# A change to a kernel

A Trainium2 kernel in raw Bass. Each change is traced through the code before it is run; then its result is given, and at the end why.

## The inputs

From the reference program:

~~~python
D_MODEL = 1024
BATCH = 1
SEQ = 512
DEPTH = 2
CHUNK = 64
D_FF = 2816
FFN_RES = 0.5
D_CONV = D_MODEL // 2
CONV_A_WIDTH = 31
N_HEADS_B = 8
HEAD_DIM = 64
D_ATTN = N_HEADS_B * HEAD_DIM
Q_BLOCK = 128
CONV_C_WIDTH = 3
D_SHORT = D_MODEL
N_EVEN = (DEPTH + 1) // 2
N_ODD = DEPTH // 2
D_IN_EVEN = 2 * D_CONV + 3 * D_ATTN + N_HEADS_B
D_IN_ODD = 3 * D_SHORT
EPS = 1e-6
kernel_name = "hybrid_conformer_fox_shortconv_trunk"
_drawn_inputs = setup_inputs
def setup_inputs(seed: int = 0) -> dict:
    key = jax.random.key(seed)
    ks = iter(jax.random.split(key, 32))
    f32 = jnp.float32
    def nrm(shape, fan_in):
        return jax.random.normal(next(ks), shape, f32) * (fan_in ** -0.5)
    def gain(shape):
        return 1.0 + 0.02 * jax.random.normal(next(ks), shape, f32)
    return {
        "x": jax.random.normal(next(ks), (BATCH, SEQ, D_MODEL), f32),
        "ffn1_norm": gain((DEPTH, D_MODEL)),
        "ffn1_w_gate": nrm((DEPTH, D_MODEL, D_FF), D_MODEL),
        "ffn1_w_up": nrm((DEPTH, D_MODEL, D_FF), D_MODEL),
        "ffn1_w_down": nrm((DEPTH, D_FF, D_MODEL), D_FF),
        "mix_norm": gain((DEPTH, D_MODEL)),
        "ffn2_norm": gain((DEPTH, D_MODEL)),
        "ffn2_w_gate": nrm((DEPTH, D_MODEL, D_FF), D_MODEL),
        "ffn2_w_up": nrm((DEPTH, D_MODEL, D_FF), D_MODEL),
        "ffn2_w_down": nrm((DEPTH, D_FF, D_MODEL), D_FF),
        "ev_w_in": nrm((N_EVEN, D_MODEL, D_IN_EVEN), D_MODEL),
        "ev_b_f": jax.random.uniform(next(ks), (N_EVEN, N_HEADS_B), f32, 1.0, 5.0),
        "ev_conv_w": nrm((N_EVEN, CONV_A_WIDTH, D_CONV), CONV_A_WIDTH),
        "ev_conv_b": 0.01 * jax.random.normal(next(ks), (N_EVEN, D_CONV), f32),
        "ev_conv_norm": gain((N_EVEN, D_CONV)),
        "ev_q_norm": gain((N_EVEN, HEAD_DIM)),
        "ev_k_norm": gain((N_EVEN, HEAD_DIM)),
        "ev_w_out": nrm((N_EVEN, D_CONV + D_ATTN, D_MODEL), D_CONV + D_ATTN),
        "od_w_in": nrm((N_ODD, D_MODEL, D_IN_ODD), D_MODEL),
        "od_conv_w": nrm((N_ODD, CONV_C_WIDTH, D_SHORT), CONV_C_WIDTH),
        "od_w_out": nrm((N_ODD, D_SHORT, D_MODEL), D_SHORT),
    }
def setup_inputs(seed=0):
    import zlib
    import numpy as np
    out = dict(_drawn_inputs(seed))
    spreads = {}
    factors = {'ffn1_norm': 3.495,
     'ffn2_norm': 4.824,
     'ev_conv_b': 5.274,
     'ev_conv_norm': 4.657,
     'ev_q_norm': 8.0,
     'ev_k_norm': 8.0}
    for name, (base, spread) in spreads.items():
        noise = np.random.default_rng([zlib.crc32(name.encode()), seed]).standard_normal(out[name].shape)
        drawn = base * np.exp(spread * noise) if base else spread * noise
        out[name] = __import__('jax').numpy.asarray(drawn.astype(out[name].dtype))
    for name, factor in factors.items():
        out[name] = (out[name] * factor).astype(out[name].dtype)
    return out
~~~

## The kernel

This version passes the check below. Parts that the changes do not touch are left out, as marked.

~~~python
import math
from contextlib import ExitStack
import concourse.bass as bass
from concourse import mybir
P = 128
BANKS = 8
EPS = 1e-6
MASKED = -1.0e30
class Phase:
    def __init__(self, kind, units, row_tiles, **more):
        self.kind, self.units, self.row_tiles = kind, units, row_tiles
        self.groups = units // 4
        self.norm = more.get("norm")
        self.next_norm = more.get("next_norm")
        self.gate = more.get("gate")
        self.source = more.get("source")
        self.weights = more.get("weights")
        self.factor = more.get("factor", 1.0)
        self.next = None
def plan(phases):
    unit = pair = gate_act = h = 0
    for n, ph in enumerate(phases):
# ... lines 23 to 33 left out
def trunk(nc, t_in, out):
    f32, f32r = mybir.dt.float32, mybir.dt.float32r
    ACT, ALU, AX = mybir.ActivationFunctionType, mybir.AluOpType, mybir.AxisListType
    x_in = t_in["x"]
    _, S, D = x_in.shape
    FF = t_in["ffn1_w_gate"].shape[2]
    CONV = t_in["ev_conv_w"].shape[2]
    TAPS = t_in["ev_conv_w"].shape[1]
    TAPS_C = t_in["od_conv_w"].shape[1]
    HEADS = t_in["ev_b_f"].shape[1]
    HD = t_in["ev_q_norm"].shape[1]
    ATT = HEADS * HD
    KD, KF, TB = D // P, FF // P, S // P
    CB, AB = CONV // P, ATT // P
    HALF = KF // 2
    QK = 2 * AB
    w = {k: v[0] if v.shape[0] == 1 else v for k, v in t_in.items() if k.startswith(("ev_w", "od_w"))}
    def swiglu(name, layer, norm, next_norm):
        return [
            Phase("pair", 2 * KF, KD, norm=norm, gate="silu",
                  weights=(t_in[name + "_w_gate"][layer], 0, t_in[name + "_w_up"][layer], 0)),
            Phase("resid", 2 * KD, HALF, next_norm=next_norm, source="h", factor=0.5,
                  weights=t_in[name + "_w_down"][layer]),
        ]
# ... lines 58 to 71 left out
    A_GATE, QKP, VP, A_OUT = phases[2], phases[3], phases[4], phases[5]
    LAST = phases[-1]
    TOTAL = LAST.unit0 + LAST.units
    base = -(-nc.sbuf_base // 64) * 64
    end = [base]
    def room(nbytes):
        at = end[0]
        end[0] += -(-nbytes // 32) * 32
        return at
    def at(name, shape, dt, offset):
        return nc.alloc_sbuf_tensor_at(name, shape, dt, offset=offset)
    def own(name, shape, dt=f32):
        return at(name, shape, dt, room(4 * math.prod(shape[1:])))
    ROW = 4 * S
    SLOT = P * HALF
    x = own("x", [P, KD, S])
    XG = room(2 * KD * ROW)
    xg_hi, xg_lo = at("xg_hi", [P, KD, S], f32r, XG), at("xg_lo", [P, KD, S], f32r, XG + KD * ROW)
    H = room(2 * KF * ROW)
# ... lines 91 to 94 left out
    GATE, ACTED, SCALED, HID = room(2 * ROW), room(2 * ROW), room(ROW), room(ROW)
# ... lines 96 to 102 left out
    WIDE = 2 * P
    ident, ones = own("ident", [P, P]), own("ones", [P, P])
    ident_r, mask_r = own("ident_r", [P, P], f32r), own("mask_r", [P, P + WIDE], f32r)
    GAINS = 6 * KD
    GAIN_COL = [(n % 3 * 2 + n // 3) * KD for n in range(6)]
    FIRST = 2 * KD
    V_CB, V_CN, V_OD = GAINS, GAINS + CB, GAINS + 2 * CB
    V_Q = V_OD + TAPS_C * KD
    NVEC = V_Q + 2
    vec = own("vec", [P, NVEC])
    conv_w = own("conv_w", [P, TAPS * CB])
    qk_gain = own("qk_gain", [P, 2])
    head_sel = own("head_sel", [P, QK, 2 * HEADS])
# ... lines 116 to 124 left out
    vec_rows = at("vec_rows", [NVEC - FIRST, P], f32, H + TB * D * 4 + 4 * P)
    conv_rows = at("conv_rows", [TAPS * CB, P], f32, H + TB * D * 4 + 8 * P)
    q_hi, q_lo = at("q_hi", [P, AB, S], f32r, H), at("q_lo", [P, AB, S], f32r, H + AB * ROW)
    k_hi, k_lo = at("k_hi", [P, AB, S], f32r, H + 2 * AB * ROW), at("k_lo", [P, AB, S], f32r, H + 3 * AB * ROW)
    VAT = H + 4 * AB * ROW
    v_hi, v_lo = at("v_hi", [P, TB, ATT], f32r, VAT), at("v_lo", [P, TB, ATT], f32r, VAT + TB * ATT * 4)
    wf_hi, wf_lo = at("wf_hi", [P, KD, P], f32r, VAT), at("wf_lo", [P, KD, P], f32r, VAT + KD * P * 4)
    CAT = VAT + 2 * TB * ATT * 4
# ... lines 133 to 135 left out
    AIN = CAT + 2 * KD * ROW
    a_in = at("a_in", [P, CB, S], f32, AIN)
    assert AIN + CB * ROW <= H + 2 * KF * ROW
    a_mean, a_root = at("a_mean", [P, S], f32, ACTED), at("a_root", [P, S], f32, ACTED + ROW)
    a_rough, a_corr = at("a_rough", [P, S], f32, SCALED), at("a_corr", [P, S], f32, HID)
    a_nrm = at("a_nrm", [P, 2, S], f32, ACTED)
    a_act = [at(f"a_act{b}", [P, S], f32, off)
             for b, off in enumerate((SCALED, HID, AIN + 2 * ROW, AIN + 3 * ROW))]
    assert HID == SCALED + ROW
    NORM_AT = H + (AB + 2) * ROW
    h_rough, h_corr = at("h_rough", [2 * HEADS, S], f32, NORM_AT), at("h_corr", [2 * HEADS, S], f32, NORM_AT + ROW)
    h_mean, h_root = (at(name, [2 * HEADS, S], f32, H + (2 * AB + 2 + n) * ROW)
                      for n, name in enumerate(("h_mean", "h_root")))
    head_rstd = at("head_rstd", [2 * HEADS, S], f32, H + (4 * AB - 1) * ROW)
    head_fan = at("head_fan", [2 * HEADS, QK, P], f32, SCALED)
    qk_nrm = at("qk_nrm", [P, 2, S], f32, ACTED)
    lf = [at(f"lf{i}", [HEADS, S], f32, H + (AB + i) * ROW) for i in range(4)]
    NPROD = 4
    tap_prod = at("tap_prod", [P, NPROD, S], f32, CAT + CB * ROW)
    CP = P
    row_sel = at("row_sel", [CP, HEADS, P], f32r, GATE)
    cum_r, ncum_r = at("cum_r", [CP, S], f32r, AIN), at("ncum_r", [CP, S], f32r, AIN + ROW)
    NPR = 4
    probs = at("probs", [P, NPR, S], f32, CAT + KD * ROW)
    pt_hi = [at(f"pt_hi{i}", [P, TB, S], f32r, XG + 2 * i * TB * ROW) for i in range(2)]
    pt_lo = [at(f"pt_lo{i}", [P, TB, S], f32r, XG + (2 * i + 1) * TB * ROW) for i in range(2)]
    y_hi, y_lo = at("y_hi", [P, KD, S], f32r, H), at("y_lo", [P, KD, S], f32r, H + KD * ROW)
    c_in = at("c_in", [P, KD, S], f32, H + 2 * KD * ROW)
    c_out = at("c_out", [P, KD, S], f32, H + 3 * KD * ROW)
    fin = at("fin", [P, 2, S], f32, XG)
    out_rows = at("out_rows", [P, 2, TB, P], f32, XG + 2 * ROW)
    assert end[0] <= nc.sbuf_top, (end[0], nc.sbuf_top)
    DVE_TILES, ACT_TILES = list(range(1, CB - 1)), [0, CB - 1]
    TAPS_A, TAPS_QK = [0, 7, 9, 7], [3, 5, 5, 5, 4, 0, 5, 3]
    TAPS_LEFT = TAPS * len(DVE_TILES) - sum(TAPS_A) - sum(TAPS_QK)
    ACT_TAPS_A, ACT_TAPS_QK = [0, 6, 7, 7], [3, 1, 4, 4, 4, 4, 4, 4]
    ACT_TAPS_V = TAPS * len(ACT_TILES) - sum(ACT_TAPS_A) - sum(ACT_TAPS_QK)
    SCALE_LAG, TURN_LAG = 2, 4
    PV_LAG, OUT_LAG = TURN_LAG + 1, TURN_LAG + 1 + TB
    Q_ORDER = [3, 0, 2, 1]
    STEPS = HEADS * TB + OUT_LAG
    TAPS_T = [3] * (TAPS_LEFT // 3) + [TAPS_LEFT % 3]
    NEXT_SPLIT = 16
    A_SUM = len(TAPS_T) + 2
    A_ROOT = A_SUM + 1
    A_SCALE = A_ROOT + TB
    A_NRM = [A_SCALE + n for n in (3, 4, 6, 7)]
    A_SILU = [A_NRM[1] + 1, A_NRM[3] + 1]
    HEAD_ORDER = [half * AB + j for j in range(AB) for half in range(2)]
    CUM_AT = 6
    V_FANS = [(0, 2), (0, 3), (2, 1), (2, 3), (3, 1), (3, 3)]
    SRC = {"h": (h_hi, h_lo), "cat": (cat_hi, cat_lo), "y": (y_hi, y_lo)}
    def raws(ap):
        return ap.bitcast(f32)
    with ExitStack() as ctx:
        bank = [ctx.enter_context(nc.psum_tensor(f"bank{i}", [P, S], f32)) for i in range(BANKS)]
        def sem(name):
            return ctx.enter_context(nc.semaphore(name))
        x_arrived = [sem(f"x_arrived{i}") for i in range(4)]
        first_arrived, first_turned, first_ready = sem("first_arrived"), sem("first_turned"), sem("first_ready")
        tap_made, tap_added = sem("tap_made"), sem("tap_added")
        vec_arrived, conv_arrived, wf_arrived = sem("vec_arrived"), sem("conv_arrived"), sem("wf_arrived")
        w_arrived = [sem(f"w_arrived{i}") for i in range(4)]
# ... lines 199 to 220 left out
        qk_out, qk_sq, qk_sum = sem("qk_out"), sem("qk_sq"), sem("qk_sum")
        qk_mean, qk_root, qk_rstd, qk_fanned = sem("qk_mean"), sem("qk_root"), sem("qk_rstd"), sem("qk_fanned")
        qk_scaled, qkhi_ready, qklo_ready = sem("qk_scaled"), sem("qkhi_ready"), sem("qklo_ready")
        vhi_ready, vlo_ready = sem("vhi_ready"), sem("vlo_ready")
# ... lines 225 to 238 left out
        def unit_view(ph, tensor, slot):
            if ph.kind == "v":
                return tensor[:, slot, 0:2 * ATT].rearrange("p (k n) -> p k n", k=2)
            return tensor[:, slot, 0:ph.row_tiles * P].rearrange("p (k n) -> p k n", k=ph.row_tiles)
        @block.sync
        def _(sp):
# ... lines 245 to 267 left out
            QD = D // len(x_arrived)
# ... lines 269 to 283 left out
        def _(pool):
# ... lines 285 to 301 left out
            def add_squares(norm):
                if norm:
                    pool.wait_ge(ssq_done, norm)
                    pool.memset(sq_sum[:, :], 0.0).then_inc(sq_cleared, 1)
                pool.wait_ge(sq_cleared, norm + 1)
                with pool.Fori(0, KD // 2) as g:
                    for half in range(2):
                        pool.wait_ge(sq_ready, g * 2 + (KD * norm + half + 1))
                        pool.tensor_tensor(sq_sum[:, :], sq_sum[:, :], sq[:, half, :], ALU.add)\
                            .then_inc(sq_added, 1)
                        pool.wait_ge(sq_added, g * 2 + (KD * norm + half + 1))
            pool_taps = [0]
            def add_taps(n):
                for m in range(pool_taps[0], min(pool_taps[0] + n, TAPS * len(ACT_TILES))):
                    b, shift = ACT_TILES[m // TAPS], m % TAPS
                    if shift == 0:
                        continue
                    p = m - m // TAPS - 1
                    pool.wait_ge(tap_made, m + 1)
                    if p:
                        pool.wait_ge(tap_added, p)
                    pool.tensor_tensor(conv[:, b, shift:S], conv[:, b, shift:S], tap_prod[:, p % NPROD, 0:S - shift],
                                       ALU.add).then_inc(tap_added, 1)
                pool_taps[0] += n
            def gates(ph):
                pool.wait_ge(rstd_ready, ph.norm + 1)
                n = ph.units // 2
                def one(f, par):
                    src = gate if ph.gate == "none" else acted
                    if ph.gate == "none":
                        pool.wait_ge(gate_scaled, f + (ph.pair0 + 1))
                    else:
                        pool.wait_ge(gate_acted, f + (ph.act0 + 1))
                    if not isinstance(f, int) or ph.pair0 + f > 0:
                        pool.wait_ge(pair_out, f + ph.pair0)
                    pool.tensor_tensor(scaled[:, :], src[:, par, :], rstd[:, :], ALU.mult).then_inc(gate_ready, 1)
                one(0, 0)
                one(1, 1)
                if ph is A_GATE:
                    add_taps(ACT_TAPS_A[1])
                    for f in range(2, n):
                        one(f, f % 2)
                        add_taps(ACT_TAPS_A[f])
                    return
                with pool.Fori(1, n // 2) as g:
                    for par in range(2):
                        one(g * 2 + par, par)
            for ph in phases:
# ... lines 350 to 362 left out
                if ph is A_GATE:
                    pool.wait_ge(pair_out, ph.pair0 + CB)
                    pool.memset(head_fan[:, :, :], 0.0).then_inc(fan_ready, 1)
                    pool.wait_ge(fan_ready, 1)
                    view = head_fan[:, :, :].rearrange("r t (a c) -> r t a c", a=2)
                    pool.affine_select(out=view, in_=view, compare_op=ALU.not_equal, fill=1.0, base=0,
                                       pattern=[[-2, QK], [-1, 2], [0, HD]], channel_multiplier=1)\
# ... lines 370 to 378 left out
                                           channel_multiplier=1).then_inc(rsel_ready if off == CP - 32 else rsel_step, 1)
                    for n in range(QK):
                        add_taps(ACT_TAPS_QK[n])
                        if n == CUM_AT - 1:
                            pool.wait_ge(conv_done, 1)
                            pool.memset(raws(cum_r[:, :]), 0.0).then_inc(cum_cleared, 1)
                            pool.memset(raws(ncum_r[:, :]), 0.0).then_inc(cum_cleared, 1)
                if ph is VP:
                    add_taps(ACT_TAPS_V)
                    pool.wait_ge(unit_done, ph.unit0 + ph.units)
                    for pt in pt_hi + pt_lo:
                        pool.memset(raws(pt[:, TB - 1, S - WIDE:S - P]), 0.0).then_inc(pt_cleared, 1)
                    pool.wait_ge(ssq_done, 2)
                    for b in range(1, CB):
                        pool.wait_ge(a_sq, b + 1)
                        if b > 1:
                            pool.wait_ge(a_added, b - 1)
                        first = sq[:, 0, :] if b == 1 else sq_sum[:, :]
                        pool.tensor_tensor(sq_sum[:, :], first, sq[:, b % 2, :], ALU.add).then_inc(a_added, 1)
                if ph.kind == "resid" and ph.next_norm is not None:
                    if ph is A_OUT:
                        pool.wait_ge(a_sum, 1)
                    add_squares(ph.next_norm)
        @block.scalar
        def _(act):
# ... lines 404 to 423 left out
            def split_hi(ph, g, u):
                if u >= 4 and isinstance(g, int) and g == ph.groups - 1:
                    ph, g, u = ph.next, 0, u - 4
                    if ph is None:
                        return
                n = ph.row_tiles * P
                i = ph.unit0 + u if not isinstance(g, int) else ph.unit0 + u + 4 * g
                if isinstance(g, int):
                    act.wait_ge(w_arrived[u % 4], 16 * (i // 4 + 1))
                    if i >= 2:
                        act.wait_ge(unit_done, i - 1)
                else:
                    act.wait_ge(w_arrived[u % 4], g * 16 + 16 * (i // 4 + 1))
                    act.wait_ge(unit_done, g * 4 + (i - 1))
                act.activation(w_hi[:, u % 2, 0:n], raw[:, u % 4, 0:n], ACT.Copy).then_inc(whi_ready, 1)
            def new_x(j, half, norm):
                act.wait_ge(x_new, j + (KD * norm + 1))
                if not isinstance(j, int) or KD * norm + j >= 2:
                    act.wait_ge(sq_added, j + (KD * norm - 1))
                one = bass.ds(j, 1)
                act.activation(xg_hi[:, one, :], x[:, one, :], ACT.Copy, scale=vec[:, bass.ds(j + GAIN_COL[norm], 1)])\
                    .then_inc(xhi_ready, 1)
                act.activation(sq[:, half:half + 1, :], x[:, one, :], ACT.Square).then_inc(sq_ready, 1)
            def norm_root(ready, n, mean, out_root, done):
                act.wait_ge(ready, n)
                act.activation(out_root, mean, ACT.Sqrt).then_inc(done, 1)
# ... lines 450 to 477 left out
            def run_groups(ph, group):
                peeled = 2 if ph is LAST else 1
                for g in range(min(peeled, ph.groups)):
                    group(g)
                if ph.groups - 1 > peeled:
                    with act.Fori(peeled, ph.groups - 1) as g:
                        group(g)
                if ph.groups > peeled:
                    group(ph.groups - 1)
            def resid(ph):
                per_tile = 2 if ph.row_tiles == HALF else 1
                def group(g):
                    for u in range(4):
                        split_hi(ph, g, u + 2)
                        if u % per_tile == per_tile - 1 and ph.next_norm is not None:
                            j = g * (4 // per_tile) + u // per_tile
                            new_x(j, (u // per_tile) % 2, ph.next_norm)
                        if ph is LAST and u % 2 == 1:
                            send(g * 2 + u // 2 - 1, 1 - u // 2)
# ... lines 497 to 515 left out
            act_taps = [0]
            def conv_taps(n):
                for m in range(act_taps[0], min(act_taps[0] + n, TAPS * len(ACT_TILES))):
                    b, shift = ACT_TILES[m // TAPS], m % TAPS
                    k = TAPS - 1 - shift
                    wk = conv_w[:, k * CB + b:k * CB + b + 1]
                    if shift == 0:
                        act.wait_ge(pair_out, A_GATE.pair0 + b + 1)
                        act.activation(conv[:, b, :], a_in[:, b, :], ACT.Identity, scale=wk,
                                       bias=vec[:, V_CB + b:V_CB + b + 1]).then_inc(tap_made, 1)
                        continue
                    p = m - m // TAPS - 1
                    if p >= NPROD:
                        act.wait_ge(tap_added, p - NPROD + 1)
                    act.activation(tap_prod[:, p % NPROD, 0:S - shift], a_in[:, b, 0:S - shift], ACT.Copy,
                                   scale=wk).then_inc(tap_made, 1)
                act_taps[0] += n
            def qk_high(n):
                t = HEAD_ORDER[n]
                dst = q_hi if t < AB else k_hi
                act.wait_ge(qk_scaled, n + 1)
                act.activation(dst[:, t % AB, :], qk_nrm[:, n % 2, :], ACT.Copy,
                               scale=qk_gain[:, t // AB:t // AB + 1]).then_inc(qkhi_ready, 1)
            def norm_squares(b, n):
                if n >= 2:
                    act.wait_ge(a_added, 1)
                act.activation(sq[:, n % 2, :], conv[:, b, :], ACT.Square).then_inc(a_sq, 1)
            def conv_silu(b):
                act.wait_ge(a_scaled, b + 1)
                act.activation(a_act[b][:, :], a_nrm[:, b % 2, :], ACT.Silu,
                               scale=vec[:, V_CN + b:V_CN + b + 1]).then_inc(a_acted, 1)
                act.wait_ge(a_acted, b + 1)
                act.activation(cat_hi[:, b, :], a_act[b][:, :], ACT.Copy).then_inc(ahi_ready, 1)
            def attention(ph):
                for t in range(STEPS):
                    if NEXT_SPLIT <= t < NEXT_SPLIT + 2:
                        split_hi(ph, 0, 4 + t - NEXT_SPLIT)
                    if t < HEADS * TB:
                        n = (Q_ORDER[t % TB] + 1) * P
                        act.wait_ge(max_ready, t + 1)
                        if t >= NPR:
                            act.wait_ge(probs_turned, t - NPR + 1)
                        act.activation(probs[:, t % NPR, 0:n], bank[t % 3][:, 0:n], ACT.Exp,
                                       bias=neg_max[:, t:t + 1], accum_out=row_sum[:, t:t + 1]).then_inc(exp_done, 1)
                    if 0 <= t - TURN_LAG < HEADS * TB:
                        tt = t - TURN_LAG
                        h, qb = tt // TB, Q_ORDER[tt % TB]
                        act.wait_ge(probs_turned, tt + 1)
                        if h >= 2:
                            act.wait_ge(pv_done, h - 1)
                        act.activation(pt_hi[h % 2][:, 0:qb + 1, qb * P:(qb + 1) * P],
                                       bank[4 + tt % 2][:, 0:(qb + 1) * P].rearrange("p (k q) -> p k q", q=P),
                                       ACT.Copy).then_inc(pthi_ready, 1)
                    if t >= TB - 1 + OUT_LAG and (t - (TB - 1) - OUT_LAG) % TB == 0:
                        h = (t - (TB - 1) - OUT_LAG) // TB
                        p0 = (h % 2) * HD
                        act.wait_ge(pv_done, h + 1)
                        act.activation(cat_hi[p0:p0 + HD, CB + h // 2, :], bank[6 + h % 2][p0:p0 + HD, :], ACT.Copy)\
                            .then_inc(ohi_ready, 1)
                    if t == 0:
                        act.wait_ge(tap_added, TAPS - 1)
                        norm_squares(0, 0)
                        act.wait_ge(conv_done, 1)
                        norm_squares(1, 1)
                    if t == len(TAPS_T):
                        act.wait_ge(conv_done, 2)
                        norm_squares(2, 2)
                    if t == A_SUM - 1:
                        act.wait_ge(tap_added, 2 * (TAPS - 1))
                        norm_squares(3, 3)
                    if t == A_ROOT:
                        norm_root(am_ready, 1, a_mean[:, :], a_root[:, :], ar_ready)
                    if t in A_SILU:
                        for b in range(CB // 2):
                            conv_silu(A_SILU.index(t) * (CB // 2) + b)
            act.wait_ge(consts_ready, 3)
            act.activation(ident_r[:, :], ident[:, :], ACT.Copy).then_inc(identr_ready, 1)
# ... lines 593 to 600 left out
            for ph in phases:
# ... lines 602 to 610 left out
                elif ph.kind == "qk":
# ... lines 612 to 615 left out
                    for i in range(ph.units):
                        if i == AB + 1:
                            norm_root(qk_mean, 1, h_mean[:, :], h_root[:, :], qk_root)
                        split_hi(ph, i // 4, i % 4 + 2)
                        act.wait_ge(qk_out, i + 1)
# ... lines 621 to 625 left out
                            act.activation(lf[2][:, :], lf[1][:, :], ACT.Exp, scale=-1.0).then_inc(lf_exp, 1)
                            act.wait_ge(lf_exp, 1)
                            act.activation(lf[3][:, :], lf[2][:, :], ACT.Ln, bias=1.0).then_inc(lf_log, 1)
                        if i == CUM_AT:
                            act.wait_ge(cum_ready, 1)
                            act.wait_ge(cum_cleared, 2)
                            for r in range(0, CP, HD):
                                act.activation(cum_r[r:r + HEADS, :], cum[:, :], ACT.Copy).then_inc(cumhi_ready, 1)
                                act.activation(ncum_r[r:r + HEADS, :], cum[:, :], ACT.Copy, scale=-1.0)\
                                    .then_inc(cumhi_ready, 1)
                        conv_taps(ACT_TAPS_QK[i])
                elif ph.kind == "v":
                    act.wait_ge(qgain_ready, 2)
                    qk_high(0)
                    qk_high(1)
                    norm_root(qk_mean, 2, h_mean[:, :], h_root[:, :], qk_root)
                    split_hi(ph, 0, 2)
                    qk_high(2)
                    qk_high(3)
                    conv_taps(ACT_TAPS_V // 2)
                    split_hi(ph, 0, 3)
                    conv_taps(ACT_TAPS_V - ACT_TAPS_V // 2)
                    for n in range(AB, QK - 1):
                        qk_high(n)
                    act.wait_ge(unit_done, ph.unit0 + ph.units)
                    act.wait_ge(col_ready, 1)
                    for tb in range(TB):
                        act.activation(v_hi[:, tb, :], bank[tb][:, :], ACT.Copy, scale=rstd_col[:, tb:tb + 1])\
                            .then_inc(vhi_ready, 1)
                    qk_high(QK - 1)
                    attention(ph)
        @block.vector
        def _(dve):
            links = [0]
            def link(instruction):
                links[0] += 1
                instruction.then_inc(step, 1)
                dve.wait_ge(step, links[0])
            def run_groups(ph, group):
                group(0)
                if ph.groups > 2:
                    with dve.Fori(1, ph.groups - 1) as g:
                        group(g)
                if ph.groups > 1:
                    group(ph.groups - 1)
            def split_lo(ph, g, u):
                if u >= 4 and isinstance(g, int) and g == ph.groups - 1:
                    ph, g, u = ph.next, 0, u - 4
                    if ph is None:
                        return
                n = ph.row_tiles * P
                dve.wait_ge(whi_ready, g * 4 + (ph.unit0 + u + 1))
                dve.tensor_tensor(w_lo[:, u % 2, 0:n], raw[:, u % 4, 0:n], raws(w_hi[:, u % 2, 0:n]), ALU.subtract)\
                    .then_inc(wlo_ready, 1)
            def xg_low(j, norm):
                dve.wait_ge(xhi_ready, j + (KD * norm + 1))
                one = bass.ds(j, 1)
                dve.scalar_tensor_tensor(xg_lo[:, one, :], x[:, one, :], vec[:, bass.ds(j + GAIN_COL[norm], 1)],
                                         raws(xg_hi[:, one, :]), ALU.mult, ALU.subtract).then_inc(xlo_ready, 1)
            def invert(mean, rough_, corr_, out_):
                link(dve.tensor_tensor(corr_, rough_, rough_, ALU.mult))
                link(dve.scalar_tensor_tensor(corr_, corr_, -0.5, mean, ALU.mult, ALU.mult))
                return dve.scalar_tensor_tensor(out_, corr_, 1.5, rough_, ALU.add, ALU.mult)
            taps = [0]
            def conv_taps(n):
                for _ in range(n):
                    b, k = DVE_TILES[taps[0] // TAPS], TAPS - 1 - taps[0] % TAPS
                    wk = conv_w[:, k * CB + b:k * CB + b + 1]
                    shift = TAPS - 1 - k
                    if shift == 0:
                        dve.wait_ge(pair_out, A_GATE.pair0 + b + 1)
                        op = dve.tensor_scalar(conv[:, b, :], a_in[:, b, :], wk, vec[:, V_CB + b:V_CB + b + 1],
                                               ALU.mult, ALU.add)
                    else:
                        op = dve.scalar_tensor_tensor(conv[:, b, shift:S], a_in[:, b, 0:S - shift], wk,
                                                      conv[:, b, shift:S], ALU.mult, ALU.add)
                    if k == 0:
                        op.then_inc(conv_done, 1)
                    else:
                        link(op)
                    taps[0] += 1
            def pair(ph):
                def group(g):
                    first = isinstance(g, int) and g == 0
                    for u in range(4):
# ... lines 711 to 719 left out
                        if first and u == 3 and ph is phases[0]:
                            dve.wait_ge(vec_turned, 2)
                            dve.tensor_copy(vec[:, FIRST:NVEC], bank[7][:, 0:NVEC - FIRST]).then_inc(vec_ready, 1)
                            dve.tensor_copy(conv_w[:, :], bank[7][:, P:P + TAPS * CB]).then_inc(vec_ready, 1)
                        if first and u == 0:
                            dve.wait_ge(ssq_done, ph.norm + 1)
# ... lines 726 to 729 left out
                            split_lo(ph, g, 3)
                            invert(mean_sq[:, :], rough[:, :], corr[:, :], rstd[:, :]).then_inc(rstd_ready, 1)
                            dve.wait_ge(rstd_ready, ph.norm + 1)
                        dve.wait_ge(unit_done, g * 4 + (ph.unit0 + u + 1))
# ... lines 734 to 787 left out
            def qk_low(n):
                t = HEAD_ORDER[n]
                lo, hi = (q_lo, q_hi) if t < AB else (k_lo, k_hi)
                dve.wait_ge(qk_fanned, n + 1)
                dve.tensor_tensor(qk_nrm[:, n % 2, :], qk_raw[:, n, :], bank[4 + n % 2][:, :], ALU.mult)\
                    .then_inc(qk_scaled, 1)
                dve.wait_ge(qkhi_ready, n + 1)
                dve.scalar_tensor_tensor(lo[:, t % AB, :], qk_nrm[:, n % 2, :], qk_gain[:, t // AB:t // AB + 1],
                                         raws(hi[:, t % AB, :]), ALU.mult, ALU.subtract).then_inc(qklo_ready, 1)
            heads = slice(0, 2 * HEADS)
            def head_mean(n):
                dve.wait_ge(qk_sum, AB * n)
                dve.tensor_scalar(h_mean[:, :], bank[5 + n][heads, :], 1.0 / HD, EPS, ALU.mult, ALU.add)\
                    .then_inc(qk_mean, 1)
            def head_invert(n):
                dve.wait_ge(qk_root, n)
                link(dve.reciprocal(h_rough[:, :], h_root[:, :]))
                if n > 1:
                    dve.wait_ge(qk_fanned, AB)
                invert(h_mean[:, :], h_rough[:, :], h_corr[:, :], head_rstd[:, :]).then_inc(qk_rstd, 1)
            def conv_norm(t):
                if t == A_SUM:
                    dve.wait_ge(a_sum, 1)
                    dve.tensor_scalar(a_mean[:, :], bank[3][:, :], 1.0 / CONV, EPS, ALU.mult, ALU.add)\
                        .then_inc(am_ready, 1)
                if A_ROOT <= t < A_ROOT + TB:
                    dve.wait_ge(ar_ready, 1)
                    part = slice((t - A_ROOT) * P, (t - A_ROOT + 1) * P)
                    link(dve.reciprocal(a_rough[:, part], a_root[:, part]))
                if t == A_SCALE:
                    link(dve.tensor_tensor(a_corr[:, :], a_rough[:, :], a_rough[:, :], ALU.mult))
                if t == A_SCALE + 1:
                    link(dve.scalar_tensor_tensor(a_corr[:, :], a_corr[:, :], -0.5, a_mean[:, :], ALU.mult, ALU.mult))
                if t == A_SCALE + 2:
                    link(dve.scalar_tensor_tensor(rstd[:, :], a_corr[:, :], 1.5, a_rough[:, :], ALU.add, ALU.mult))
                if t in A_NRM:
                    b = A_NRM.index(t)
                    if b >= 2:
                        dve.wait_ge(a_acted, b - 1)
                    dve.tensor_tensor(a_nrm[:, b % 2, :], conv[:, b, :], rstd[:, :], ALU.mult).then_inc(a_scaled, 1)
            def attention(ph):
                qk_low(0)
                qk_low(1)
                head_mean(2)
                split_lo(ph, 0, 2)
                qk_low(2)
                qk_low(3)
                head_invert(2)
                dve.wait_ge(cumhi_ready, 2 * (CP // HD))
                for r in range(32, CP, HD):
                    dve.tensor_tensor(cum_r[r:r + HEADS, :], cum[:, :], raws(cum_r[0:HEADS, :]), ALU.subtract)\
                        .then_inc(cumlo_ready, 1)
                    dve.tensor_tensor(ncum_r[r:r + HEADS, :], raws(cum_r[0:HEADS, :]), cum[:, :], ALU.subtract)\
                        .then_inc(cumlo_ready, 1)
                split_lo(ph, 0, 3)
                for n in range(AB, QK - 1):
                    qk_low(n)
                for tb in range(TB):
                    dve.wait_ge(vhi_ready, tb + 1)
                    dve.scalar_tensor_tensor(v_lo[:, tb, :], bank[tb][:, :], rstd_col[:, tb:tb + 1],
                                             raws(v_hi[:, tb, :]), ALU.mult, ALU.subtract).then_inc(vlo_ready, 1)
                qk_low(QK - 1)
                for t in range(STEPS):
                    if t < HEADS * TB:
                        n = (Q_ORDER[t % TB] + 1) * P
                        dve.wait_ge(scores_done, t + 1)
                        dve.tensor_reduce(neg_max[:, t:t + 1], bank[t % 3][:, 0:n], AX.X, ALU.max, negate=True)\
                            .then_inc(max_ready, 1)
                    if 0 <= t - SCALE_LAG < HEADS * TB:
                        tt = t - SCALE_LAG
                        n = (Q_ORDER[tt % TB] + 1) * P
                        dve.wait_ge(exp_done, tt + 1)
                        link(dve.reciprocal(row_inv[:, tt:tt + 1], row_sum[:, tt:tt + 1]))
                        dve.tensor_scalar(probs[:, tt % NPR, 0:n], probs[:, tt % NPR, 0:n], row_inv[:, tt:tt + 1], None,
                                          ALU.mult).then_inc(probs_ready, 1)
                    if 0 <= t - TURN_LAG < HEADS * TB:
                        tt = t - TURN_LAG
                        h, qb = tt // TB, Q_ORDER[tt % TB]
                        dve.wait_ge(pthi_ready, tt + 1)
                        dst = (slice(None), slice(0, qb + 1), slice(qb * P, (qb + 1) * P))
                        dve.tensor_tensor(pt_lo[h % 2][dst],
                                          bank[4 + tt % 2][:, 0:(qb + 1) * P].rearrange("p (k q) -> p k q", q=P),
                                          raws(pt_hi[h % 2][dst]), ALU.subtract).then_inc(ptlo_ready, 1)
                    if t >= TB - 1 + OUT_LAG and (t - (TB - 1) - OUT_LAG) % TB == 0:
                        h = (t - (TB - 1) - OUT_LAG) // TB
                        p0 = (h % 2) * HD
                        dve.wait_ge(ohi_ready, h + 1)
                        dve.tensor_tensor(cat_lo[p0:p0 + HD, CB + h // 2, :], bank[6 + h % 2][p0:p0 + HD, :],
                                          raws(cat_hi[p0:p0 + HD, CB + h // 2, :]), ALU.subtract).then_inc(olo_ready, 1)
                    if t < len(TAPS_T):
                        conv_taps(TAPS_T[t])
                    conv_norm(t)
                    if NEXT_SPLIT <= t < NEXT_SPLIT + 2:
                        split_lo(ph, 0, 4 + t - NEXT_SPLIT)
                    if t == HEADS * TB - 1 + TURN_LAG:
                        dve.wait_ge(probs_turned, HEADS * TB)
                        dve.wait_ge(ahi_ready, CB)
                        for b in range(CB):
                            dve.tensor_tensor(cat_lo[:, b, :], a_act[b][:, :], raws(cat_hi[:, b, :]), ALU.subtract)\
                                .then_inc(alo_ready, 1)
# ... lines 888 to 945 left out
        def _(pe):
            def product(dst, a, b, start, stop):
                pe.matmul(dst, a[0], b[0], start=start, stop=False)
                pe.matmul(dst, a[0], b[1], start=False, stop=False)
                return pe.matmul(dst, a[1], b[0], start=False, stop=stop)
            def weights(ph, u):
                return [unit_view(ph, t, u % 2) for t in (w_hi, w_lo)]
            def run_groups(ph, group):
                peeled = 2 if ph is LAST else 1
                for g in range(min(peeled, ph.groups)):
                    group(g)
                if ph.groups > peeled:
                    with pe.Fori(peeled, ph.groups) as g:
                        group(g)
            def projection(ph, g, u, wait_x=False, before=None):
                if before is None:
                    pe.wait_ge(wlo_ready, g * 4 + (ph.unit0 + u + 1))
                wh, wl = weights(ph, u)
                for k in range(KD):
                    if before:
                        before(k)
                    if wait_x:
                        pe.wait_ge(xlo_ready, KD * ph.norm + k + 1)
                    last = product(bank[u][:, :], (wh[:, k, :], wl[:, k, :]), (xg_hi[:, k, :], xg_lo[:, k, :]),
                                   k == 0, k == KD - 1)
                last.then_inc(unit_done, 1)
            def pair(ph):
                def group(g):
                    first = isinstance(g, int) and g == 0
                    for u in range(4):
# ... lines 976 to 985 left out
                        if first and u == 1 and ph is phases[0]:
# ... lines 987 to 991 left out
                            pe.transpose(bank[7][:, P:P + TAPS * CB], conv_rows[:, :],
                                         ident[0:TAPS * CB, 0:TAPS * CB]).then_inc(vec_turned, 1)
                        if first and u == 0:
                            pe.wait_ge(sq_added, KD * (ph.norm + 1))
# ... lines 996 to 998 left out
            def turn_x(j):
                if j >= 2:
                    pe.wait_ge(x_new, j - 1)
                if j % (KD // len(x_arrived)) == 0:
                    pe.wait_ge(x_arrived[j // (KD // len(x_arrived))], 16)
                for tb in range(TB):
                    last = pe.transpose(bank[4 + j % 2][:, tb * P:(tb + 1) * P], x_rows[:, tb, j * P:(j + 1) * P],
                                        ident[:, :])
                last.then_inc(x_turned, 1)
            def turn_in(k):
                for j in ((0, 1, 2) if k == 0 else (k + 2,)):
                    if j < KD:
                        turn_x(j)
                if k == 0:
                    pe.wait_ge(wlo_ready, 1)
# ... lines 1014 to 1048 left out
            X_LAST = KD * 6
            def turn_out(j, half):
                pe.wait_ge(x_new, j + (X_LAST + 1))
                if not isinstance(j, int) or j >= 2:
                    pe.wait_ge(out_staged, j - 1)
                for tb in range(TB):
                    last = pe.transpose(bank[6 + half][:, tb * P:(tb + 1) * P], fin[:, half, tb * P:(tb + 1) * P],
                                        ident[:, :])
                last.then_inc(out_turned, 1)
            def attention():
                def scores(t):
                    h, qb = t // TB, Q_ORDER[t % TB]
                    n, p0, j = (qb + 1) * P, (h % 2) * HD, h // 2
                    dst, qs = bank[t % 3], slice(qb * P, (qb + 1) * P)
                    n = max(n, WIDE)
                    rows = slice(p0, p0 + HD)
                    if t >= 3:
                        pe.wait_ge(exp_done, t - 2)
                    else:
                        pe.wait_ge(vlo_ready, t + 1)
                    if t % (2 * TB) == 0:
                        pe.wait_ge(qklo_ready, 2 * (h // 2 + 1))
                    product(dst[:, 0:n], (q_hi[rows, j, qs], q_lo[rows, j, qs]),
                            (k_hi[rows, j, 0:n], k_lo[rows, j, 0:n]), True, False)
                    pe.matmul(dst[:, 0:n], row_sel[rows, h, :], ncum_r[rows, 0:n], start=False, stop=False)
                    pe.matmul(dst[:, 0:n].rearrange("p (k c) -> p k c", c=P), cum_r[rows, qs],
                              row_sel[rows, h:h + 1, :].broadcast_to([HD, n // P, P]), start=False, stop=False)
                    c0 = max(qb - 1, 0) * P
                    m0 = (qb - c0 // P) * P
                    pe.matmul(dst[:, c0:c0 + WIDE], ident_r[:, :], mask_r[:, P - m0:P - m0 + WIDE],
                              start=False, stop=True).then_inc(scores_done, 1)
                for t in range(STEPS):
                    if t < HEADS * TB:
                        scores(t)
                    if t == A_SUM:
                        pe.wait_ge(vlo_ready, TB)
                        pe.wait_ge(a_added, CB - 1)
                        pe.matmul(bank[3][:, :], ones[:, :], sq_sum[:, :], start=True, stop=True).then_inc(a_sum, 1)
                    if 0 <= t - TURN_LAG < HEADS * TB:
                        tt = t - TURN_LAG
                        pe.wait_ge(probs_ready, tt + 1)
                        if tt >= 2:
                            pe.wait_ge(ptlo_ready, tt - 1)
                        for kb in range(Q_ORDER[tt % TB] + 1):
                            last = pe.transpose(bank[4 + tt % 2][:, kb * P:(kb + 1) * P],
                                                probs[:, tt % NPR, kb * P:(kb + 1) * P], ident[:, :])
                        last.then_inc(probs_turned, 1)
                    first = TB - 1 + PV_LAG
                    if first <= t < first + HEADS * TB:
                        h, kb = (t - first) // TB, (t - first) % TB
                        if kb == 0:
                            pe.wait_ge(ptlo_ready, TB * (h + 1))
                            if h == 0:
                                pe.wait_ge(vlo_ready, TB)
                                pe.wait_ge(pt_cleared, 4)
                            if h >= 2:
                                pe.wait_ge(olo_ready, h - 1)
                        cols = slice((h // 2) * P, (h // 2 + 1) * P)
                        c0 = min(kb * P, S - WIDE)
                        last = product(bank[6 + h % 2][:, c0:S], (v_hi[:, kb, cols], v_lo[:, kb, cols]),
                                       (pt_hi[h % 2][:, kb, c0:S], pt_lo[h % 2][:, kb, c0:S]), kb == 0, kb == TB - 1)
                        if kb == TB - 1:
                            last.then_inc(pv_done, 1)
            def fan(n):
                if n == 0:
                    pe.wait_ge(fan_ready, 2)
                    pe.wait_ge(col_ready, 1)
                if n % AB == 0:
                    pe.wait_ge(qk_rstd, n // AB + 1)
                if n >= 2:
                    pe.wait_ge(qk_scaled, n - 1)
                pe.matmul(bank[4 + n % 2][:, :], head_fan[:, HEAD_ORDER[n], :], head_rstd[:, :],
                          start=True, stop=True).then_inc(qk_fanned, 1)
            def head_sum(n):
                pe.wait_ge(qk_sq, n + 1)
                pe.matmul(bank[6 + n // AB][0:2 * HEADS, :], head_sel[:, HEAD_ORDER[n], :], sq[:, n % 2, :],
                          start=n % AB == 0, stop=n % AB == AB - 1).then_inc(qk_sum, 1)
            pe.wait_ge(consts_ready, 3)
            pe.wait_ge(first_arrived, 16)
            pe.transpose(bank[7][:, 0:FIRST], first_rows[:, :], ident[0:FIRST, 0:FIRST]).then_inc(first_turned, 1)
            for ph in phases:
                if ph.kind == "pair":
                    pair(ph)
                elif ph.kind == "resid":
# ... lines 1133 to 1180 left out
_INS = ["x", "ffn1_norm", "ffn1_w_gate", "ffn1_w_up", "ffn1_w_down", "mix_norm", "ffn2_norm", "ffn2_w_gate",
        "ffn2_w_up", "ffn2_w_down", "ev_w_in", "ev_b_f", "ev_conv_w", "ev_conv_b", "ev_conv_norm", "ev_q_norm",
        "ev_k_norm", "ev_w_out", "od_w_in", "od_conv_w", "od_w_out"]
def kernel(**inputs):
# ... lines 1185 to 1189 left out
    for name in _INS:
        a = np.ascontiguousarray(inputs[name])
        arrays[f"in_{name}"] = a
        t_in[name] = nc.dram_tensor(f"in_{name}", a.shape, mybir.dt.from_np(a.dtype), kind="ExternalInput").ap()
    out = nc.dram_tensor("out", inputs["x"].shape, mybir.dt.float32, kind="ExternalOutput").ap()
# ... lines 1195 to 1197 left out
~~~

## The check

Each version is built for the chip and then run in the instruction-level simulator with its race detector on. The run must end, and the outputs must be finite and agree with the reference within bounds. A version can fail by a data race, a semaphore race, a deadlock, NaN or inf, wrong values, a read of memory that it has not written, or a refusal by the build. The simulator fills memory that was never written with NaN and refuses most reads of bytes that still belong to an earlier tile.

## Change 1, to the kernel above

~~~diff
--- before.py
+++ after.py
@@ -146,7 +146,8 @@
     h_rough, h_corr = at("h_rough", [2 * HEADS, S], f32, NORM_AT), at("h_corr", [2 * HEADS, S], f32, NORM_AT + ROW)
     h_mean, h_root = (at(name, [2 * HEADS, S], f32, H + (2 * AB + 2 + n) * ROW)
                       for n, name in enumerate(("h_mean", "h_root")))
-    head_rstd = at("head_rstd", [2 * HEADS, S], f32, H + (4 * AB - 1) * ROW)
+    head_rstd = [at(f"head_rstd{n}", [2 * HEADS, S], f32, H + (4 * AB - 2 + n) * ROW)
+                 for n in range(2)]
     head_fan = at("head_fan", [2 * HEADS, QK, P], f32, SCALED)
     qk_nrm = at("qk_nrm", [P, 2, S], f32, ACTED)
     lf = [at(f"lf{i}", [HEADS, S], f32, H + (AB + i) * ROW) for i in range(4)]
@@ -169,21 +170,22 @@
     TAPS_A, TAPS_QK = [0, 7, 9, 7], [3, 5, 5, 5, 4, 0, 5, 3]
     TAPS_LEFT = TAPS * len(DVE_TILES) - sum(TAPS_A) - sum(TAPS_QK)
     ACT_TAPS_A, ACT_TAPS_QK = [0, 6, 7, 7], [3, 1, 4, 4, 4, 4, 4, 4]
-    ACT_TAPS_V = TAPS * len(ACT_TILES) - sum(ACT_TAPS_A) - sum(ACT_TAPS_QK)
+    ACT_TAPS_V = 4
     SCALE_LAG, TURN_LAG = 2, 4
-    PV_LAG, OUT_LAG = TURN_LAG + 1, TURN_LAG + 1 + TB
+    PV_LAG, OUT_LAG = TURN_LAG + 2, TURN_LAG + 2 + TB
     Q_ORDER = [3, 0, 2, 1]
     STEPS = HEADS * TB + OUT_LAG
-    TAPS_T = [3] * (TAPS_LEFT // 3) + [TAPS_LEFT % 3]
+    TAPS_T = [2] * (TAPS_LEFT // 2) + [TAPS_LEFT % 2]
     NEXT_SPLIT = 16
-    A_SUM = len(TAPS_T) + 2
+    A_SUM = 10
+    assert len(TAPS_T) <= A_SUM - 3
     A_ROOT = A_SUM + 1
     A_SCALE = A_ROOT + TB
     A_NRM = [A_SCALE + n for n in (3, 4, 6, 7)]
     A_SILU = [A_NRM[1] + 1, A_NRM[3] + 1]
     HEAD_ORDER = [half * AB + j for j in range(AB) for half in range(2)]
     CUM_AT = 6
-    V_FANS = [(0, 2), (0, 3), (2, 1), (2, 3), (3, 1), (3, 3)]
+    V_FANS = [(1, 0), (1, 2), (2, 1), (2, 3), (3, 1), (3, 3)]
     SRC = {"h": (h_hi, h_lo), "cat": (cat_hi, cat_lo), "y": (y_hi, y_lo)}
     def raws(ap):
         return ap.bitcast(f32)
@@ -388,6 +390,7 @@
                     pool.wait_ge(unit_done, ph.unit0 + ph.units)
                     for pt in pt_hi + pt_lo:
                         pool.memset(raws(pt[:, TB - 1, S - WIDE:S - P]), 0.0).then_inc(pt_cleared, 1)
+                    add_taps(TAPS * len(ACT_TILES))
                     pool.wait_ge(ssq_done, 2)
                     for b in range(1, CB):
                         pool.wait_ge(a_sq, b + 1)
@@ -572,12 +575,13 @@
                         act.wait_ge(pv_done, h + 1)
                         act.activation(cat_hi[p0:p0 + HD, CB + h // 2, :], bank[6 + h % 2][p0:p0 + HD, :], ACT.Copy)\
                             .then_inc(ohi_ready, 1)
-                    if t == 0:
+                    conv_taps(2)
+                    if t == A_SUM - 3:
                         act.wait_ge(tap_added, TAPS - 1)
                         norm_squares(0, 0)
                         act.wait_ge(conv_done, 1)
                         norm_squares(1, 1)
-                    if t == len(TAPS_T):
+                    if t == A_SUM - 2:
                         act.wait_ge(conv_done, 2)
                         norm_squares(2, 2)
                     if t == A_SUM - 1:
@@ -635,16 +639,15 @@
                                     .then_inc(cumhi_ready, 1)
                         conv_taps(ACT_TAPS_QK[i])
                 elif ph.kind == "v":
+                    norm_root(qk_mean, 2, h_mean[:, :], h_root[:, :], qk_root)
                     act.wait_ge(qgain_ready, 2)
                     qk_high(0)
                     qk_high(1)
-                    norm_root(qk_mean, 2, h_mean[:, :], h_root[:, :], qk_root)
                     split_hi(ph, 0, 2)
                     qk_high(2)
                     qk_high(3)
-                    conv_taps(ACT_TAPS_V // 2)
                     split_hi(ph, 0, 3)
-                    conv_taps(ACT_TAPS_V - ACT_TAPS_V // 2)
+                    conv_taps(ACT_TAPS_V)
                     for n in range(AB, QK - 1):
                         qk_high(n)
                     act.wait_ge(unit_done, ph.unit0 + ph.units)
@@ -802,9 +805,7 @@
             def head_invert(n):
                 dve.wait_ge(qk_root, n)
                 link(dve.reciprocal(h_rough[:, :], h_root[:, :]))
-                if n > 1:
-                    dve.wait_ge(qk_fanned, AB)
-                invert(h_mean[:, :], h_rough[:, :], h_corr[:, :], head_rstd[:, :]).then_inc(qk_rstd, 1)
+                invert(h_mean[:, :], h_rough[:, :], h_corr[:, :], head_rstd[n - 1][:, :]).then_inc(qk_rstd, 1)
             def conv_norm(t):
                 if t == A_SUM:
                     dve.wait_ge(a_sum, 1)
@@ -826,13 +827,13 @@
                         dve.wait_ge(a_acted, b - 1)
                     dve.tensor_tensor(a_nrm[:, b % 2, :], conv[:, b, :], rstd[:, :], ALU.mult).then_inc(a_scaled, 1)
             def attention(ph):
+                head_mean(2)
                 qk_low(0)
+                head_invert(2)
                 qk_low(1)
-                head_mean(2)
                 split_lo(ph, 0, 2)
                 qk_low(2)
                 qk_low(3)
-                head_invert(2)
                 dve.wait_ge(cumhi_ready, 2 * (CP // HD))
                 for r in range(32, CP, HD):
                     dve.tensor_tensor(cum_r[r:r + HEADS, :], cum[:, :], raws(cum_r[0:HEADS, :]), ALU.subtract)\
@@ -1117,7 +1118,7 @@
                     pe.wait_ge(qk_rstd, n // AB + 1)
                 if n >= 2:
                     pe.wait_ge(qk_scaled, n - 1)
-                pe.matmul(bank[4 + n % 2][:, :], head_fan[:, HEAD_ORDER[n], :], head_rstd[:, :],
+                pe.matmul(bank[4 + n % 2][:, :], head_fan[:, HEAD_ORDER[n], :], head_rstd[n // AB][:, :],
                           start=True, stop=True).then_inc(qk_fanned, 1)
             def head_sum(n):
                 pe.wait_ge(qk_sq, n + 1)
~~~

### Trace

1. Hunks in order.
- `head_rstd` becomes two [16, S] buffers at H rows 14 and 15.
- Tap constants: `ACT_TAPS_V` is 4, `PV_LAG` 6, `OUT_LAG` 10, `TAPS_T` in twos, `A_SUM` 10, and the first two `V_FANS` places move.
- Pool: a final `add_taps(62)` after the `pt` memsets (`tap_made`, `tap_added`, conv, `tap_prod`).
- ACT attention: `conv_taps(2)` at every t; the squares move to t = 7, 8, 9.
- ACT "v": `norm_root(qk_mean, 2, ...)` goes first and fewer taps follow.
- DVE `head_invert`: the `qk_fanned` wait is gone and the output is `head_rstd[n - 1]`.
- DVE attention: `head_mean(2)` comes first, and `head_invert(2)` follows `qk_low(0)`.
- PE `fan` reads `head_rstd[n // AB]`.

2. Sizes: AB = CB = TB = 4, KD = QK = HEADS = 8, TAPS = 31, and a row is 2048 bytes. In H, q_hi takes rows 0-3, q_lo 4-7, k_hi 8-11, k_lo 12-15, v 16-23, cat_hi 24-31, cat_lo 32-39 and a_in 40-43. `4 * AB - 2 + n` gives rows 14 and 15, which are k_lo tiles 2 and 3. The printed aliases nearby from the QK phase are h_rough 6, h_corr 7, h_mean 10, h_root 11 and lf 4-7. None touches row 14. Placements in lines 133-135 and 116-124 are left out.

3. Is `head_rstd[0]` overwritten while fans still read it? HEAD_ORDER is 0,4,1,5,2,6,3,7. Row 14 is k_lo tile 2, written by `qk_low(5)` after `dve.wait_ge(qk_fanned, 6)`. Fans 0-3 are the only readers of buffer 0, so they are complete. Row 15 is written by `qk_low(7)`, after `qk_fanned` 8. `n // AB` gives 0 for fans 0-3 and 1 for fans 4-7, and `qk_rstd` 1 and 2 are waited at n = 0 and 4. The two outputs no longer share bytes, so the removed wait protected nothing in buffer 1.

4. What else did that wait order? `head_invert(2)` writes h_rough (row 6) and h_corr (row 7). `qk_low(0)`, now before it, writes row 4; `qk_low(1)` writes row 12. q_lo tiles 2 and 3 come from `qk_low(4)` and `qk_low(6)`, behind fan 4, which waits `qk_rstd` 2. k_hi tiles 2 and 3 (h_mean, h_root) are written by `qk_high(5)` and `qk_high(7)`, behind `qk_scaled` 6 and 8, also past `qk_rstd` 2. `head_mean(2)` overwrites h_mean after ACT's first root, since `head_invert(1)` waited `qk_root` 1. Closed.

5. Can the new start of the V phase deadlock? DVE waits `qk_sum` 8, ACT waits `qk_mean` 2. `head_sum(7)` needs `qk_sq` 8. Its place in PE's stream is left out; a place behind fan 2 would block, since fan 2 waits `qk_scaled` 1. The old DVE order needed only two scaled tiles before `head_mean(2)`, so it does not prove the place. The fan dispatch is in lines 1133-1180, also left out. Six `V_FANS` entries fit fans 2-7, with fans 0 and 1, which need no `qk_scaled`, ahead; the first pair moves later, from unit 0 to unit 1.

6. With that reading: `qk_low(0)` and `qk_low(1)` need fans 0 and 1. ACT then runs `split_hi(ph, 0, 2)`, needing V unit 0 done, which holds no fan now. DVE reaches `split_lo(ph, 0, 2)` after `head_invert(2)`, whose `qk_root` 2 ACT issued first. Fans 2 and 3 sit in unit 1 and need `qk_scaled` 1 and 2: met. `split_hi` 3 needs unit 1 done and `qk_high(3)`: met by fan 3. Fans 4 and 5 in unit 2 need `qk_rstd` 2, `qk_scaled` 3 and 4: met. Fans 6 and 7 in unit 3 need 5 and 6, given after `split_lo` 3. No cycle.

7. ACT tap counts: 20 + 28 + 4 = 52 of 62, so 10 remain, made at t = 0..4. First V tap m = 48, p = 46 waits `tap_added` 43; Pool has 46 after the QK part. The fourth V tap m = 51, p = 49, brings Pool to 50 before it waits `unit_done`. At t = 0, m = 52, 53 wait 47, 48. At t = 2, m = 56 has p = 54 and waits 51: Pool is past `unit_done` since ACT itself waited for the same value. At t = 4, m = 61 has p = 59 and waits 56. Pool ends at 60. From t = 5 the `min` makes the loop empty. Each slot is rewritten only after Pool's add of p - 4.

8. Do late taps clash with attention memory? `tap_prod` is rows 28-31 and probs rows 32-35. cat_hi tile 4 is first written at t = 13, after ACT waited `tap_added` 60 at t = 9. The taps read a_in tile 3 at row 43; cum_r and ncum_r hold rows 40 and 41. `a_act[3]` overwrites row 43 at t = 23 on ACT, after `a_scaled`, long past the last tap. Tile 2 at row 42 is read by DVE taps until t = 4 and written at t = 23 too.

9. DVE taps: 62 - 23 - 30 = 9, giving [2,2,2,2,1], length 5; the assertion 5 <= 7 holds. `conv_done` 2 comes at t = 4. Squares 0 and 1 at t = 7 wait tap_added 30 and conv_done 1; square 2 at t = 8 waits `a_added` 1 and conv_done 2; square 3 at t = 9 waits 60. Pool adds b = 1 after both first squares, so sq slots are free for 2 and 3. PE at t = 10 waits `a_added` 3, fed by ACT at t = 9, which needs only step-9 work issued before it. No cycle.

10. Norm schedule: `A_ROOT` 11, `A_SCALE` 15, `A_NRM` 18, 19, 21, 22, `A_SILU` 20, 23. The rstd write is at 17, before 18. The `a_nrm` writes at 21 and 22 wait `a_acted` 1 and 2, from t = 20. `ahi_ready` 4 is complete at t = 23, before DVE needs it at 35. `a_act[0]` and `[1]` reuse SCALED and HID after a_rough and a_corr are consumed.

11. PV: first = 9, last at 40, and STEPS = 42 gives t = 0..41. Head h finishes PV at t = 12 + 4h and is evacuated at 13 + 4h; h = 7 falls at 41. Is pt double buffering too tight now? ACT at t = 12 (head 2) waits `pv_done` 1, issued by PE at t = 12. PE there waits exp_done 10, probs_ready 9 and ptlo_ready 7, all from DVE and ACT steps at or before 10. At t = 36 no head remains; at t = 32 head 7 waits pv_done 6, issued at 32. For bank reuse PE at 9 + 4h waits olo_ready h - 1, given at 5 + 4h. Banks 6 and 7 stay ordered, as the PSUM page of the Trainium skill demands bank-level guards between engines.

12. Bank 3: the sum is at t = 10 after `vlo_ready` 4 and DVE reads after `a_sum`. A_OUT's sq_sum memset waits `a_sum`; ACT's later sq writes follow `am_ready`, hence `a_added` 3. Operands of the new fan and invert are same-shape SBUF tensors from partition 0, legal as before.

13. No printed fault was found. The riskiest access is `head_rstd[0]` on row 14 with the removed wait; `dve.wait_ge(qk_fanned, n + 1)` in `qk_low(5)` closes it on the k_lo side. Residual risk is the unseen place of `head_sum(7)` and unseen buffers near row 14. The forecast is a pass.

Verdict before the run: it passes the check (chance of passing: 85 in 100).

### Result

The version passed the check.

## Why change 1 passed

A near version deadlocked:

~~~text
DeadlockException: Deadlock detected!
simulate(): machine quiescent with 53 timeline(s) still parked — deadlock:
  core 0 I-1007: parked on SemWait { wait: SyncWait { sync_type: semaphore, id: 107, ant_name: Some("tap_made"), wait_mode: sem_ge_imm, wait_value: Some(49), wait_reg: None }, receive_overhead_ns: 8 }
  core 0 I-1787: parked on SemWait { wait: SyncWait { sync_type: semaphore, id: 169, ant_name: Some("qk_scaled"), wait_mode: sem_ge_imm, wait_value: Some(2), wait_reg: None }, receive_overhead_ns: 8 }
[cut]
~~~

From that version to this one:

~~~diff
--- before.py
+++ after.py
@@ -147,5 +147,6 @@
     h_mean, h_root = (at(name, [2 * HEADS, S], f32, H + (2 * AB + 2 + n) * ROW)
                       for n, name in enumerate(("h_mean", "h_root")))
-    head_rstd = at("head_rstd", [2 * HEADS, S], f32, H + (4 * AB - 1) * ROW)
+    head_rstd = [at(f"head_rstd{n}", [2 * HEADS, S], f32, H + (4 * AB - 2 + n) * ROW)
+                 for n in range(2)]
     head_fan = at("head_fan", [2 * HEADS, QK, P], f32, SCALED)
     qk_nrm = at("qk_nrm", [P, 2, S], f32, ACTED)
@@ -805,7 +806,5 @@
                 dve.wait_ge(qk_root, n)
                 link(dve.reciprocal(h_rough[:, :], h_root[:, :]))
-                if n > 1:
-                    dve.wait_ge(qk_fanned, AB)
-                invert(h_mean[:, :], h_rough[:, :], h_corr[:, :], head_rstd[:, :]).then_inc(qk_rstd, 1)
+                invert(h_mean[:, :], h_rough[:, :], h_corr[:, :], head_rstd[n - 1][:, :]).then_inc(qk_rstd, 1)
             def conv_norm(t):
                 if t == A_SUM:
@@ -1120,5 +1119,5 @@
                 if n >= 2:
                     pe.wait_ge(qk_scaled, n - 1)
-                pe.matmul(bank[4 + n % 2][:, :], head_fan[:, HEAD_ORDER[n], :], head_rstd[:, :],
+                pe.matmul(bank[4 + n % 2][:, :], head_fan[:, HEAD_ORDER[n], :], head_rstd[n // AB][:, :],
                           start=True, stop=True).then_inc(qk_fanned, 1)
             def head_sum(n):
~~~

The easiest place to break was the DVE start of the V phase, where `head_invert(2)` now sits between `qk_low(0)` and `qk_low(1)`. The near version had this order but one `head_rstd`, so `head_invert(2)` kept `dve.wait_ge(qk_fanned, AB)`, that is 4. The fourth fan, n = 3, runs `pe.wait_ge(qk_scaled, n - 1)`, value 2, and the second `qk_scaled` comes from `qk_low(1)`, behind `head_invert(2)` on the same queue.

That closes a cycle. The message's wait on `qk_scaled` 2 is likely fan 3's or that of ACT's `qk_high(1)`; it names no engine. Pool's wait on `tap_made` 49 is a consequence: 49 is the first V tap, m = 48, and ACT reaches it only after `qk_high(1)`.

Two buffers make the wait unnecessary. Fans 0 to 3 read `head_rstd[0]` and fans 4 to 7 read `head_rstd[1]` through `head_rstd[n // AB]`, while the second inversion writes only `head_rstd[1]`. The new row 14 is k_lo tile 2, rewritten by `qk_low(5)` only after `dve.wait_ge(qk_fanned, n + 1)`, value 6. In the original kernel the wait was harmless, because `qk_low(0)` to `qk_low(3)` preceded `head_invert(2)`. The deciding rule, that a queue must not wait for work needing a later increment of its own, comes from the code and fits the message.

On a chip. No chip run of this version is shown, and a pass in the simulator leaves that open.

The trace in hindsight. The forecast was right. Step 3 decided the memory side: separate buffers, with `qk_low(5)` behind `qk_fanned` 6. Step 6 walked the fans and found no cycle, but the trace never said that keeping the removed wait in the new order would itself deadlock, so the purpose of the split was only half reached. Steps 5 and 6 rested on the left-out fan dispatch and `head_sum(7)` placement; the pass settles that this placement does not block in the simulator. It also leaves no detected conflict on row 14, the other doubt in step 13.

To carry over. When a step is moved earlier on an in-order queue, check each wait inside it against increments that the same queue now issues later. If a buffer is split to drop such a wait, check that every reader selects the right copy and that the new bytes are rewritten only after their last reader.
